# Residual/FFN-in phase: the low-part cut of `m` tile 1 moved from GpSimd to Vector and first FFN weight splits moved later on Vector, with extra TensorE matmuls in the gap before the last tile's results

A Trainium2 kernel in raw Bass, reviewed for correctness before it was run.

## The reference

~~~python
import math
import jax
import jax.numpy as jnp
from jax import lax
import numpy as np
D_MODEL = 1024
BATCH = 1
SEQ = 1024
DEPTH = 1
GRID_W = 64
CTX_LEN = 256
EPS = 1e-6
ROPE_THETA = 10000.0
Q_BLOCK = 128
BRANCH_WIDTH = D_MODEL // 2
N_BRANCH = 3
DA_HEADS = 4
DA_V_DIM = BRANCH_WIDTH // DA_HEADS
DA_QK_DIM = DA_V_DIM // 2
POOL_WINDOWS = (2, 4, 8, 16)
POOL_GROUPS = 4
POOL_GROUP = BRANCH_WIDTH // POOL_GROUPS
WA_HEAD_DIM = 64
WA_HEADS = BRANCH_WIDTH // WA_HEAD_DIM
WA_KV_HEADS = 2
WA_GROUP = WA_HEADS // WA_KV_HEADS
WA_WINDOW = 128
WA_BLOCK = 128
D_FF = ((8 * D_MODEL + 3 * 256 - 1) // (3 * 256)) * 256
IN_SPLITS = (
    DA_HEADS * 2 * DA_QK_DIM,
    DA_HEADS * 2 * DA_QK_DIM,
    DA_HEADS * DA_V_DIM,
    BRANCH_WIDTH,
    WA_HEADS * WA_HEAD_DIM,
    WA_KV_HEADS * WA_HEAD_DIM,
    WA_KV_HEADS * WA_HEAD_DIM,
    N_BRANCH * D_MODEL,
)
IN_WIDTH = (3 * DA_HEADS * 2 * DA_QK_DIM - DA_HEADS * 2 * DA_QK_DIM + DA_HEADS * DA_V_DIM
            + BRANCH_WIDTH + WA_HEADS * WA_HEAD_DIM + 2 * WA_KV_HEADS * WA_HEAD_DIM
            + N_BRANCH * D_MODEL)
kernel_name = 'hybrid_diffattn_pool_swa_adaln_block'
def rms_norm(x, g):
    xf = x.astype(jnp.float32)
    y = xf * lax.rsqrt(jnp.mean(xf * xf, axis=-1, keepdims=True) + EPS)
    return (y * g.astype(jnp.float32)).astype(x.dtype)
def modulate(x, g, shift, scale):
    return rms_norm(x, g) * (1 + scale) + shift
def axial_rope_tables(n, dim):
    rows = n // GRID_W
    row = jnp.repeat(jnp.arange(rows, dtype=jnp.float32), GRID_W)
    col = jnp.tile(jnp.arange(GRID_W, dtype=jnp.float32), rows)
    n_freq = dim // 4
    inv = ROPE_THETA ** (-jnp.arange(n_freq, dtype=jnp.float32) / n_freq)
    ang = jnp.concatenate([row[:, None] * inv, col[:, None] * inv], axis=-1)
    return jnp.cos(ang), jnp.sin(ang)
def apply_rope(x, cos, sin):
    shp = (cos.shape[0],) + (1,) * (x.ndim - 3) + (cos.shape[1],)
    cs = cos.reshape(shp).astype(x.dtype)
    sn = sin.reshape(shp).astype(x.dtype)
    x1 = x[..., 0::2]
    x2 = x[..., 1::2]
    return jnp.stack([x1 * cs - x2 * sn, x1 * sn + x2 * cs], axis=-1).reshape(x.shape)
def split_mixer_inputs(z):
    b, n = z.shape[:2]
    parts = []
    start = 0
    for w in IN_SPLITS:
        parts.append(z[..., start:start + w])
        start += w
    qa, ka, va, u, qw, kw, vw, gates = parts
    return (qa.reshape(b, n, DA_HEADS, 2, DA_QK_DIM),
            ka.reshape(b, n, DA_HEADS, 2, DA_QK_DIM),
            va.reshape(b, n, DA_HEADS, DA_V_DIM),
            u,
            qw.reshape(b, n, WA_HEADS, WA_HEAD_DIM),
            kw.reshape(b, n, WA_KV_HEADS, WA_HEAD_DIM),
            vw.reshape(b, n, WA_KV_HEADS, WA_HEAD_DIM),
            gates)
def diff_attention(q, k, v, lam, g_sub, lam_init):
    b, nq = q.shape[:2]
    nb = nq // Q_BLOCK
    qb = q.reshape((b, nb, Q_BLOCK) + q.shape[2:]).swapaxes(0, 1)
    scale = DA_QK_DIM ** -0.5
    def one(qblk):
        s = jnp.einsum('bqhsd,bkhsd->bhsqk', qblk, k).astype(jnp.float32) * scale
        p = jax.nn.softmax(s, axis=-1)
        a = p[:, :, 0] - lam * p[:, :, 1]
        return jnp.einsum('bhqk,bkhe->bqhe', a.astype(v.dtype), v)
    o = lax.map(one, qb).swapaxes(0, 1).reshape(b, nq, DA_HEADS, DA_V_DIM)
    o = rms_norm(o, g_sub) * (1 - lam_init)
    return o.reshape(b, nq, DA_HEADS * DA_V_DIM)
def multiscale_pool(u, w_pool, pool_scale):
    b, n, _ = u.shape
    uf = u.reshape(b, n, POOL_GROUPS, POOL_GROUP).astype(jnp.float32)
    csum = jnp.concatenate([jnp.zeros((b, 1, POOL_GROUPS, POOL_GROUP), jnp.float32),
                            lax.cumsum(uf, axis=1)], axis=1)
    w = jnp.array(POOL_WINDOWS, dtype=jnp.int32)
    t = jnp.arange(n, dtype=jnp.int32)[:, None]
    lo = jnp.clip(t - w // 2, 0, n)
    hi = jnp.clip(t + w - w // 2, 0, n)
    grp = jnp.arange(POOL_GROUPS)[None, :]
    wsum = csum[:, hi, grp] - csum[:, lo, grp]
    count = (hi - lo).astype(jnp.float32)[..., None]
    pooled = (wsum / count - uf).astype(u.dtype)
    y = jnp.einsum('bngc,gcd->bngd', pooled, w_pool).reshape(b, n, BRANCH_WIDTH)
    return y * pool_scale
def sink_softmax(s, sink):
    sk = sink.astype(jnp.float32)[:, :, None, None]
    m = jnp.maximum(jnp.max(s, axis=-1, keepdims=True), sk)
    e = jnp.exp(s - m)
    return e / (jnp.sum(e, axis=-1, keepdims=True) + jnp.exp(sk - m))
def window_sink_attention(q, k, v, kc, vc, sink):
    b, n = q.shape[:2]
    nb = n // WA_BLOCK
    pad = ((0, 0), (WA_BLOCK, WA_BLOCK), (0, 0), (0, 0))
    kp = jnp.pad(k, pad)
    vp = jnp.pad(v, pad)
    qb = q.reshape(b, nb, WA_BLOCK, WA_KV_HEADS, WA_GROUP, WA_HEAD_DIM).swapaxes(0, 1)
    sink_g = sink.reshape(WA_KV_HEADS, WA_GROUP)
    scale = WA_HEAD_DIM ** -0.5
    band = 3 * WA_BLOCK
    rel = jnp.arange(band)[None, :] - WA_BLOCK - jnp.arange(WA_BLOCK)[:, None]
    band_ok = jnp.abs(rel) <= WA_WINDOW
    def one(args):
        i, qblk = args
        kb = lax.dynamic_slice_in_dim(kp, i * WA_BLOCK, band, axis=1)
        vb = lax.dynamic_slice_in_dim(vp, i * WA_BLOCK, band, axis=1)
        kpos = (i - 1) * WA_BLOCK + jnp.arange(band)
        ok = band_ok & ((kpos >= 0) & (kpos < n))[None, :]
        s_band = jnp.einsum('bqkgd,bjkd->bkgqj', qblk, kb).astype(jnp.float32) * scale
        s_band = jnp.where(ok, s_band, -jnp.inf)
        s_ctx = jnp.einsum('bqkgd,bjkd->bkgqj', qblk, kc).astype(jnp.float32) * scale
        p = sink_softmax(jnp.concatenate([s_band, s_ctx], axis=-1), sink_g)
        vv = jnp.concatenate([vb, vc], axis=1)
        return jnp.einsum('bkgqj,bjkd->bqkgd', p.astype(v.dtype), vv)
    o = lax.map(one, (jnp.arange(nb, dtype=jnp.int32), qb))
    return o.swapaxes(0, 1).reshape(b, n, WA_HEADS * WA_HEAD_DIM)
def context_sink_attention(q, k, v, sink):
    b, n = q.shape[:2]
    qg = q.reshape(b, n, WA_KV_HEADS, WA_GROUP, WA_HEAD_DIM)
    s = jnp.einsum('bqkgd,bjkd->bkgqj', qg, k).astype(jnp.float32) * WA_HEAD_DIM ** -0.5
    p = sink_softmax(s, sink.reshape(WA_KV_HEADS, WA_GROUP))
    o = jnp.einsum('bkgqj,bjkd->bqkgd', p.astype(v.dtype), v)
    return o.reshape(b, n, WA_HEADS * WA_HEAD_DIM)
def merge_branches(ya, yb, yc, gates, w_branch, w_out):
    b, n = gates.shape[:2]
    g = jax.nn.sigmoid(gates.reshape(b, n, N_BRANCH, D_MODEL))
    m = (g[:, :, 0] * (ya @ w_branch[0]) + g[:, :, 1] * (yb @ w_branch[1])
         + g[:, :, 2] * (yc @ w_branch[2]))
    return m @ w_out
def swiglu(h, w_in, w_out):
    gate, up = jnp.split(h @ w_in, 2, axis=-1)
    return (jax.nn.silu(gate) * up) @ w_out
def setup_inputs(seed: int = 0) -> dict:
    key = jax.random.key(seed)
    ks = jax.random.split(key, 17)
    def nrm(k, shape, s):
        return jax.random.normal(k, shape, jnp.float32) * s
    return {
        'x': nrm(ks[0], (BATCH, SEQ, D_MODEL), 1.0),
        'c': nrm(ks[1], (BATCH, D_MODEL), 1.0),
        'ctx': nrm(ks[2], (BATCH, CTX_LEN, D_MODEL), 1.0),
        'c_ctx': nrm(ks[3], (D_MODEL,), 1.0),
        'w_ada': nrm(ks[4], (DEPTH, D_MODEL, 6 * D_MODEL), 0.5 * D_MODEL ** -0.5),
        'b_ada': nrm(ks[5], (DEPTH, 6 * D_MODEL), 0.02),
        'norm_g': 1.0 + nrm(ks[6], (DEPTH, 4, D_MODEL), 0.02),
        'w_in': nrm(ks[7], (DEPTH, D_MODEL, IN_WIDTH), D_MODEL ** -0.5),
        'da_lambda': nrm(ks[8], (DEPTH, 4, DA_QK_DIM), 0.1),
        'da_subln_g': 1.0 + nrm(ks[9], (DEPTH, DA_V_DIM), 0.02),
        'pool_w': nrm(ks[10], (DEPTH, POOL_GROUPS, POOL_GROUP, POOL_GROUP), POOL_GROUP ** -0.5),
        'pool_scale': 1.0 + nrm(ks[11], (DEPTH, BRANCH_WIDTH), 0.02),
        'wa_sink': nrm(ks[12], (DEPTH, WA_HEADS), 0.5),
        'w_branch': nrm(ks[13], (DEPTH, N_BRANCH, BRANCH_WIDTH, D_MODEL), BRANCH_WIDTH ** -0.5),
        'w_out': nrm(ks[14], (DEPTH, D_MODEL, D_MODEL), D_MODEL ** -0.5),
        'w_ffn_in': nrm(ks[15], (DEPTH, D_MODEL, 2 * D_FF), D_MODEL ** -0.5),
        'w_ffn_out': nrm(ks[16], (DEPTH, D_FF, D_MODEL), D_FF ** -0.5),
    }
def reference(x, c, ctx, c_ctx, w_ada, b_ada, norm_g, w_in, da_lambda, da_subln_g,
              pool_w, pool_scale, wa_sink, w_branch, w_out, w_ffn_in, w_ffn_out):
    n = x.shape[1]
    cos_a, sin_a = axial_rope_tables(n, DA_QK_DIM)
    cos_w, sin_w = axial_rope_tables(n, WA_HEAD_DIM)
    xc = ctx
    for l in range(DEPTH):
        mod_x = jnp.split((jax.nn.silu(c) @ w_ada[l] + b_ada[l])[:, None, :], 6, axis=-1)
        mod_c = jnp.split((jax.nn.silu(c_ctx) @ w_ada[l] + b_ada[l])[None, None, :], 6, axis=-1)
        lam_init = 0.8 - 0.6 * math.exp(-0.3 * l)
        lp = da_lambda[l].astype(jnp.float32)
        lam = jnp.exp(jnp.sum(lp[0] * lp[1])) - jnp.exp(jnp.sum(lp[2] * lp[3])) + lam_init
        hc = modulate(xc, norm_g[l, 0], mod_c[0], mod_c[1])
        qac, kac, vac, uc, qwc, kwc, vwc, gatec = split_mixer_inputs(hc @ w_in[l])
        h = modulate(x, norm_g[l, 0], mod_x[0], mod_x[1])
        qa, ka, va, u, qw, kw, vw, gate = split_mixer_inputs(h @ w_in[l])
        qa = apply_rope(qa, cos_a, sin_a)
        ka = apply_rope(ka, cos_a, sin_a)
        qw = apply_rope(qw, cos_w, sin_w)
        kw = apply_rope(kw, cos_w, sin_w)
        ya = diff_attention(qa, jnp.concatenate([ka, kac], axis=1),
                            jnp.concatenate([va, vac], axis=1), lam, da_subln_g[l], lam_init)
        yb = multiscale_pool(u, pool_w[l], pool_scale[l])
        yc = window_sink_attention(qw, kw, vw, kwc, vwc, wa_sink[l])
        mix = merge_branches(ya, yb, yc, gate, w_branch[l], w_out[l])
        x = x + mod_x[2] * rms_norm(mix, norm_g[l, 1])
        h2 = modulate(x, norm_g[l, 2], mod_x[3], mod_x[4])
        x = x + mod_x[5] * rms_norm(swiglu(h2, w_ffn_in[l], w_ffn_out[l]), norm_g[l, 3])
        if l < DEPTH - 1:
            yac = diff_attention(qac, kac, vac, lam, da_subln_g[l], lam_init)
            ybc = multiscale_pool(uc, pool_w[l], pool_scale[l])
            ycc = context_sink_attention(qwc, kwc, vwc, wa_sink[l])
            mixc = merge_branches(yac, ybc, ycc, gatec, w_branch[l], w_out[l])
            xc = xc + mod_c[2] * rms_norm(mixc, norm_g[l, 1])
            h2c = modulate(xc, norm_g[l, 2], mod_c[3], mod_c[4])
            xc = xc + mod_c[5] * rms_norm(swiglu(h2c, w_ffn_in[l], w_ffn_out[l]), norm_g[l, 3])
    return x
_drawn_inputs = setup_inputs
def setup_inputs(seed=0):
    import zlib
    import numpy as np
    out = dict(_drawn_inputs(seed))
    spreads = {}
    factors = {'norm_g': 4.145, 'da_lambda': 5.024, 'da_subln_g': 8.0, 'pool_scale': 8.0, 'wa_sink': 8.0}
    for name, (base, spread) in spreads.items():
        noise = np.random.default_rng([zlib.crc32(name.encode()), seed]).standard_normal(out[name].shape)
        drawn = base * np.exp(spread * noise) if base else spread * noise
        out[name] = jnp.asarray(drawn.astype(out[name].dtype))
    for name, factor in factors.items():
        out[name] = (out[name] * factor).astype(out[name].dtype)
    return out
~~~

## The kernel before

This version passed the check below.

Parts that the change does not touch are left out, as marked.

~~~python
import math
from contextlib import ExitStack
import numpy as np
import concourse.bass as bass
from concourse import mybir
F32 = mybir.dt.float32
F32R = mybir.dt.float32r
BF16 = mybir.dt.bfloat16
ALU = mybir.AluOpType
ACT = mybir.ActivationFunctionType
AX = mybir.AxisListType
P = 128
D = 1024
SEQ = 1024
CTX = 256
TOK = SEQ + CTX
KC = D // P
TL = SEQ // P
TT = TOK // P
HALF = 512
NH = SEQ // HALF
GRID_W = 64
EPS = 1e-6
ROPE_THETA = 10000.0
HD = 64
DA_HEADS = 4
DA_V = 128
WA_HEADS = 8
WA_KV = 2
WA_GROUP = WA_HEADS // WA_KV
BW = 512
BC = BW // P
POOL_WINDOWS = (2, 4, 8, 16)
D_FF = ((8 * D + 3 * 256 - 1) // (3 * 256)) * 256
FC = D_FF // P
LAM_INIT = 0.8 - 0.6 * math.exp(-0.3 * 0)
SCALE = HD ** -0.5
MASKED = -1e30
GW = 3 * P
UNITS = 6
KH = KC // 2
# ... lines 42 to 65 left out
def overlay(nc, skip, name, shape, dtype=F32, side="left"):
    with ExitStack() as held:
        if skip:
            held.enter_context(nc.sbuf_tensor(f"{name}_skip", [P, skip], F32, side=side))
        return held.enter_context(nc.sbuf_tensor(name, shape, dtype, side=side))
def mixer_in(nc, sem, block, banks, io, keep):
    h_hi, h_lo, ident, neg_lam, sub_g = (keep[n] for n in ("h_hi", "h_lo", "ident", "neg_lam", "sub_g"))
    room = keep["room"][:]
    ADA, ADA_BUFS = 2 * KC, 8
    GROUP = 32
    GROUPS = P // GROUP
    VW = 5 * HD
    PRODUCTS = 7
    UN = [(c, k) for c in range(3) for k in range(KC)]
    CH = [range(0, 4), range(4, 8), range(8, 10)]
    PAIRS = "ggrgrururgrgr" + "g" * 7
    NP = len(PAIRS)
# ... lines 83 to 85 left out
    with ExitStack() as ctx:
        sb = lambda n, s, d=F32: ctx.enter_context(nc.sbuf_tensor(n, s, d))
# ... lines 88 to 123 left out
        MOVING = [B11, T1, T3, B21, T2, B22, T4]
# ... lines 125 to 128 left out
        SWAP = [d ^ 1 for d in range(32)]
        LATE = [14, 15, 16, 17]
# ... lines 131 to 173 left out
        SPREAD = {2: {6: 8, 7: 9}, 3: {1: 10, 2: 11, 3: 12, 4: 13, 6: 14, 7: 15},
# ... lines 175 to 300 left out
        def _(pe):
# ... lines 302 to 309 left out
            def turn_rows(k):
                pe.wait_ge(row_ready, k + 1)
                for j in range(2):
                    mm = pe.matmul(row_bank(k)[:, 2 * P + 2 * j:2 * P + 2 * j + 2], rows[:, k % 2, j * P:(j + 1) * P], fold[:],
                                   start=True, stop=True)
                mm.then_inc(row_turned, 1)
            def keep_busy(count):
                for _ in range(count):
                    pe.matmul(banks[0][:, 0:P], ost[:, 0, 0:P], ost[:, 0, P:2 * P], start=True, stop=True)
            def conditioning(k):
                if k >= 2:
# ... lines 321 to 389 left out
            BANK = (0, 2, 3, 0, 1, 2, 3)
            ONTO = (3, 5, 6)
# ... lines 392 to 413 left out
        SUMS = {1: 2, 2: 1, 4: 3, 5: 4}
# ... lines 415 to 929 left out
HEAD_DMAS = 7
# ... lines 931 to 955 left out
def diff(nc, sem, block, banks, io, keep):
    psum, ident, neg_lam, o, ss = keep["psum"], keep["ident"], keep["neg_lam"], keep["o"], keep["o_ss"]
    TILES = DA_HEADS * TL
    LAG_TURN, LAG_AV = 2, 3
    COLS = [(0, HALF), (HALF, HALF), (2 * HALF, TOK - 2 * HALF)]
    with ExitStack() as ctx:
        sb = lambda n, s, d=F32: ctx.enter_context(nc.sbuf_tensor(n, s, d))
        RING_P = 3
# ... lines 964 to 977 left out
        PAD = max(POOL_WINDOWS) // 2
        WW = SEQ + 2 * PAD
        G, PIECES = len(POOL_WINDOWS), 2 * KC
# ... lines 981 to 995 left out
        RING = ("low", "high", "last")
        KEYS = {"low": range(0, 4), "high": range(4, 8), "last": range(8, TT)}
        STEPS = TILES + LAG_AV
# ... lines 999 to 1088 left out
        def _(pe):
# ... lines 1090 to 1093 left out
            def scores(i, s):
# ... lines 1095 to 1105 left out
                for c, (c0, w) in enumerate(COLS):
                    out = banks[3 * s + c][:, 0:w]
                    pe.matmul(out, q, k_st[j][:, s, c0:c0 + w], start=True, stop=False)
                    mm = pe.matmul(out, q, k_sw[j][:, s, c0:c0 + w], start=False, stop=True)
                mm.then_inc(sc_done[s], 1)
            def turn(t, i, what):
# ... lines 1112 to 1143 left out
        def _(act):
            def exp(i, s):
                N = i
# ... lines 1147 to 1244 left out
def window(nc, sem, block, banks, io, keep):
    psum, ident, y_hi, y_lo = keep["psum"], keep["ident"], keep["y_hi"], keep["y_lo"]
    o_da, ss, sub_g = keep["o"], keep["o_ss"], keep["sub_g"]
    KU = 2 * TL
    UN = WA_KV * KU
    BAND = 3 * P
    KEYS = CTX + BAND
    GROUPS = 2 * BC
    DA_STEPS = [9 + 3 * g for g in range(GROUPS)]
    POOL_STEPS = [7 + 3 * g for g in range(GROUPS)]
    ROW_STEPS = (4, 5, 5, 6)
    with ExitStack() as ctx:
        sb = lambda n, s, d=F32: ctx.enter_context(nc.sbuf_tensor(n, s, d))
# ... lines 1258 to 1306 left out
        STEPS = UN + 3
        LAST = UN - 1
        POOL_FROM = 9
        COND_STEPS = (0, 1)
# ... lines 1311 to 1373 left out
        def _(pe):
# ... lines 1375 to 1378 left out
            def scores(u):
# ... lines 1380 to 1391 left out
                for s in range(2):
# ... lines 1393 to 1399 left out
                    keys = (kc1[:, 0, :], kc1[:, 1, :]) if kv else (k_st[:, 0:CTX], k_sw[:, 0:CTX])
                    pe.matmul(banks[2 * s][:, CTX:HALF], q, keys[0], start=True, stop=False)
                    pe.matmul(banks[2 * s][:, CTX:HALF], q, keys[1], start=False, stop=True)
                    out, cols = banks[2 * s + 1][:, 0:width], slice(band * P, band * P + width)
                    pe.matmul(out, q, k_st[:, cols], start=True, stop=False)
                    pe.matmul(out, q, k_sw[:, cols], start=False, stop=False)
                    sides = slice(0, 3, 2)
                    if width == BAND:
                        mm = pe.matmul(out.rearrange("p (a n) -> p a n", n=P)[:, sides, :], ident_r[:],
                                       mask_r[:].rearrange("p (a n) -> p a n", n=P)[:, sides, :], start=False, stop=True)
                    else:
                        m0 = (band - 2 - (blk - 1)) * P
                        mm = pe.matmul(out, ident_r[:], mask_r[:, m0:m0 + width], start=False, stop=True)
                    mm.then_inc(sc_done[s], 1)
            def turn(u):
# ... lines 1415 to 1446 left out
            def pool_product(g):
# ... lines 1448 to 1450 left out
                weight = [w[:, g // NH, :] for w in (pw_hi, pw_lo)]
                parts_product(pe, bank, weight, (y_part(y_hi, 1, g), y_part(y_lo, 1, g)), True, True).then_inc(turned[b], 1)
            def row_sum(n):
                if n == 0:
                    pe.wait_ge(ones_ready, 1)
                    pe.wait_ge(*att["late"])
                b, bank = use("row", n)
                pe.matmul(bank, ones, late_rows[:, n * HALF:(n + 1) * HALF], start=True, stop=True).then_inc(turned[b], 1)
            def cond_sums(part):
                b, bank = use("cond", part)
# ... lines 1461 to 1463 left out
                for n in range(KC):
                    mm = pe.matmul(bank[:, n:n + 1], keep["stage"][part][:, n * P:(n + 1) * P], one[:], start=True, stop=True)
                mm.then_inc(turned[b], 1)
            pe.wait_ge(*att["cleared"])
# ... lines 1468 to 1725 left out
def merge_first(nc, sem, banks, keep):
    w0_hi, w0_lo = keep["w0_parts"]
    y_hi, y_lo = keep["y_hi"], keep["y_lo"]
    first = {"hi": sem("mg_w0_hi"), "lo": sem("mg_w0_lo"), "acc": sem("mg_acc")}
    def product(pe, i, ks=range(BC)):
        pe.wait_ge(first["lo"], i + 1)
        for k in ks:
            mm = wide_product(pe, [banks[2 * i + n] for n in range(NH)], (w0_hi[:, i, k, :], w0_lo[:, i, k, :]),
                              [(y_hi[i][:, k, n * HALF:(n + 1) * HALF], y_lo[i][:, k, n * HALF:(n + 1) * HALF])
                               for n in range(NH)], k == 0, k == BC - 1)
# ... lines 1736 to 1741 left out
    def lo(pool, i):
        pool.wait_ge(first["hi"], i + 1)
        pool.tensor_tensor(w0_lo[:, i], keep["b_raw"][0][:, i], w0_hi[:, i].bitcast(F32), ALU.subtract).then_inc(first["lo"], 1)
    first["product"], first["act"], first["pool"] = product, hi, lo
    keep["merge_first"] = first
def merge(nc, sem, block, banks, io, keep):
    y_hi, y_lo, m = keep["y_hi"], keep["y_lo"], keep["m"]
    psum, first, done = keep["psum"], keep["merge_first"], keep["branches"]
    with ExitStack() as ctx:
        sb = lambda n, s, d=F32: ctx.enter_context(nc.sbuf_tensor(n, s, d))
# ... lines 1752 to 1833 left out
def residual_ffn_in(nc, sem, block, banks, io, keep):
    psum, ident, m, h2, b1_hi, b1_lo = (keep[n] for n in ("psum", "ident", "m", "h2", "b1_hi", "b1_lo"))
    A2, B2, row = keep["A2"], keep["B2"], keep["gate_row"]
    FH = TL // 2
    PRODUCTS = 7
    LAST = TL - 1
    stage = keep["stage"]
    with ExitStack() as ctx:
        sb = lambda n, s, d=F32: ctx.enter_context(nc.sbuf_tensor(n, s, d))
        w_in = keep["o_in"] + [sem(f"rs_w_in{j}") for j in range(2, 6)]
        before, passed, m_first = keep["merge"], sem("rs_passed"), sem("rs_m_first")
        FIRST = (0, 1, 5, 6, 2, 3, 4, 7)
        PLACE = {0: 0, 1: 1, 5: 2, 6: 3, 2: 4, 3: 5, 4: 0, 7: 1}
        chunk_at = lambda k: FIRST.index(k) + 1
        with ExitStack() as first:
            fb = lambda n, s, d=F32: first.enter_context(nc.sbuf_tensor(n, s, d))
# ... lines 1850 to 1852 left out
            ss, rs = fb("o_ss", [P, 2, 2]), fb("o_rs", [P, 2, 2])
        m_hi, m_lo = keep["cut_hi"], keep["cut_lo"]
        w_raw = [w[:] for w in stage] + [keep["o_raw"][:, j, :] for j in range(4)]
        x_in, x_out = ([sem(f"rs_{n}{j}") for j in range(2)] for n in ("x_in", "x_out"))
        w_hi_ready, w_lo_ready, m_hi_ready, m_lo_ready = (sem(f"rs_{n}") for n in ("w_hi", "w_lo", "m_hi", "m_lo"))
        acc_done, ss_ready, mean_ready, root_ready, taken = (sem(f"rs_{n}") for n in ("acc", "ss", "mean", "root", "taken"))
        x_ready, xn_ready, turned, full_ready, h_ready, sums_done, dve = (
            sem(f"rs_{n}") for n in ("x", "xn", "turned", "full", "h", "sums", "dve"))
        chunk_done, part_hi, part_lo, t2_sum, t4_sum = (sem(f"rs_{n}") for n in ("chunk", "part_hi", "part_lo", "t2_sum", "t4_sum"))
        s3 = sb("i_s3", [P, KH, P])
        own_hi, own_lo = sb("i_hi", [P, 3, KH, P], F32R), sb("i_lo", [P, 3, KH, P], F32R)
# ... lines 1864 to 1868 left out
        i_in = keep["i_in"]
        f_hi = [m_hi[0][:, 0:KH], own_hi[:, 0], own_hi[:, 1], m_hi[0][:, KH:KC], m_hi[1][:, 0:KH], m_hi[1][:, KH:KC], own_hi[:, 2]]
        f_lo = [m_lo[0][:, 0:KH], own_lo[:, 0], own_lo[:, 1], m_lo[0][:, KH:KC], m_lo[1][:, 0:KH], m_lo[1][:, KH:KC], own_lo[:, 2]]
        parts = keep["m_parts"]
        t1_part, t3_part = ((parts[:, 0, n], parts[:, 1, n]) for n in range(2))
        t2_part, b22_part, t4_part = ((t_hi[:, n], t_lo[:, n]) for n in (T2, B22, T4))
        b11_part, b21_part = ((b1_hi[:, a:a + KH, :], b1_lo[:, a:a + KH, :]) for a in (0, KH))
        MOVING = [b11_part, t1_part, t3_part, b21_part, t2_part, b22_part, t4_part]
        src = {T2: h2[:, 0:KH, 0:HALF], B22: h2[:, KH:KC, HALF:SEQ], T4: h2[:, KH:KC, 0:HALF]}
        t1, u2 = row[:, 0:HALF], row[:, HALF:SEQ]
        out = [h2[:, 2 * j:2 * j + 2, HALF:SEQ] for j in range(2)]
        fw_hi_ready, fw_lo_ready, s_ready, prod_done, t1_ready, p5_ready, z_ready, u2_ready, fx_ready, silu_ready, f_ready, fdve = (
            sem(f"fi_{n}") for n in ("w_hi", "w_lo", "s", "acc", "t1", "p5", "z", "u2", "x", "silu", "f", "dve"))
        w0_hi, w0_lo, prod0 = sem("fi_w0_hi"), sem("fi_w0_lo"), sem("fi_acc0")
        W0 = (6, 1, 2, 4, 5)
        ORDER0 = (0, 3, 1, 2, 4, 6, 5)
        w0_at = lambda i: W0.index(i) + 1
        prod0_at = lambda i: ORDER0.index(i) + 1
        t_hi_ready = [sem(f"fi_t_hi_{n}") for n in ("T2", "B22", "T4")]
# ... lines 1888 to 1918 left out
        def _(sp):
# ... lines 1920 to 1932 left out
            for t in range(TL):
# ... lines 1934 to 1937 left out
                if t:
                    sp.wait_ge(x_ready, t)
                    sp.dma_start(io["x_mid"][t - 1], x[(t - 1) % 2][:]).then_inc(x_out[(t - 1) % 2], 16)
            sp.wait_ge(chunk_done, 6)
            for j in range(2):
                sp.dma_start(raw[1][j], w_ff[1, j]).then_inc(i_in[1], 16)
# ... lines 1944 to 1947 left out
            def step(p, q):
                if q:
                    sp.wait_ge(fw_lo_ready, p * PRODUCTS + PRODUCTS)
                else:
                    sp.wait_ge(m_lo_ready, TL + 1)
                    sp.wait_ge(w0_lo, len(W0))
                for j in range(2):
                    sp.dma_start(raw[q % 2][j], w_ff[p + 2, j]).then_inc(i_in[q % 2], 16)
# ... lines 1956 to 1980 left out
        def _(pe):
            BANK = (0, 2, 3, 0, 1, 2, 3)
            ONTO = (3, 5, 6)
# ... lines 1984 to 1986 left out
                    pe.wait_ge(full_ready, KC * (t - 1))
                else:
                    pe.wait_ge(*before["banks"][2 + t])
                for k in range(KC):
                    mm = pe.transpose(turned_x(t, k), xn[:, k * P:(k + 1) * P], ident[:])
                mm.then_inc(turned, 1)
            def product(i, q, ready=lambda k: None):
                mh, ml = MOVING[i]
                for k in range(KH):
                    ready(k)
                    mm = parts_product(pe, banks[4 * (q % 2) + BANK[i]], (f_hi[i][:, k, :], f_lo[i][:, k, :]),
                                       (mh[:, k, :], ml[:, k, :]), k == 0 and i not in ONTO, k == KH - 1, i in ONTO)
                return mm
            pe.wait_ge(*before["cleared"])
            pe.sem_inc(passed, 1)
            for t in range(TL):
                if t == 0:
                    pe.wait_ge(m_first, 2)
                else:
                    pe.wait_ge(m_lo_ready, t + 1)
                if t < 2:
                    pe.wait_ge(*before["banks"][t])
                else:
                    pe.wait_ge(taken, t - 1)
                for k in FIRST if t == 0 else range(KC):
                    if t == 0:
                        pe.wait_ge(w_lo_ready, chunk_at(k))
                        if k == KC - 1:
                            pe.wait_ge(m_lo_ready, 1)
                    for n in range(NH):
                        mm = parts_product(pe, banks[2 * (t % 2) + n], (m_hi[t % 2][:, k, :], m_lo[t % 2][:, k, :]),
                                           (w_hi[:, k, n * HALF:(n + 1) * HALF], w_lo[:, k, n * HALF:(n + 1) * HALF]),
                                           k == 0, k == KC - 1)
                    if t == LAST and k < KC - 1:
                        mm.then_inc(chunk_done, 1)
                mm.then_inc(acc_done, 1)
                if t:
                    turn(t - 1)
            pe.wait_ge(m_lo_ready, TL + 1)
            pe.wait_ge(taken, TL - 1)
            pe.wait_ge(h_ready, FH)
            product(0, 0).then_inc(prod0, 1)
            pe.wait_ge(t1_ready, 1)
            product(3, 0).then_inc(prod0, 1)
            turn(LAST)
            pe.wait_ge(fw_lo_ready, PRODUCTS + 1)
            pe.wait_ge(full_ready, KC * LAST)
            mm = product(0, 1)
            pe.wait_ge(w0_lo, w0_at(1))
            pe.wait_ge(part_lo, 2 * FH - 1)
            pe.wait_ge(taken, TL)
            product(1, 0).then_inc(prod0, 1)
            pe.wait_ge(w0_lo, w0_at(2))
            pe.wait_ge(part_lo, 2 * FH)
            product(2, 0).then_inc(prod0, 1)
            pe.wait_ge(w0_lo, w0_at(4))
            pe.wait_ge(t_lo_ready[T2], 1)
            product(4, 0, lambda k: pe.wait_ge(t2b_lo_ready, k // 2 + 1)).then_inc(prod0, 1)
            pe.wait_ge(w0_lo, w0_at(6))
            pe.wait_ge(z_ready, 1)
            product(6, 0, lambda k: pe.wait_ge(t_lo_ready[T4], k + 1)).then_inc(prod0, 1)
            pe.wait_ge(w0_lo, w0_at(5))
            product(5, 0, lambda k: pe.wait_ge(t_lo_ready[B22], k + 1)).then_inc(prod0, 1)
            pe.wait_ge(prod0, PRODUCTS)
            pe.sem_inc(prod_done, PRODUCTS + 1)
            pe.wait_ge(full_ready, KC * TL)
            def step(p, q):
                for i in range(1 if q == 1 else 0, PRODUCTS):
                    pe.wait_ge(fw_lo_ready, p * PRODUCTS + i + 1)
                    if i == 0:
                        pe.wait_ge(f_ready, p * 2 + 2)
                    if i == 3:
                        pe.wait_ge(t1_ready, p + 1)
                    if i == 5:
                        pe.wait_ge(z_ready, p + 1)
                    product(i, q).then_inc(prod_done, 1)
            step(1, 1)
            step(2, 2)
            with pe.Fori(1, FC // 2 - 1) as it:
                for j in range(2):
                    step(it * 2 + (1 + j), 3 + j)
            step(FC - 1, FC - 1)
        @block.scalar
        def _(act):
            def cut_m(t):
                if t >= 2:
                    act.wait_ge(acc_done, t - 1)
                act.activation(m_hi[t % 2][:], m[:, :, t * P:(t + 1) * P], ACT.Copy).then_inc(m_hi_ready, 1)
            def square(t):
                act.wait_ge(acc_done, t + 1)
# ... lines 2077 to 2093 left out
            def cut_ff():
                act.wait_ge(acc_done, LAST)
                act.wait_ge(i_in[0], 32)
                act.activation(m_hi[0][:], raw[0][0], ACT.Copy).then_inc(m_hi_ready, 1)
            def t1_hi(t):
                if t == FH:
                    act.wait_ge(m_lo_ready, TL)
                act.wait_ge(sums_done, 2 * (t - FH) + 1)
                act.activation(t1_part[0][:, :, first_half(t)], h2[:, 0:KH, first_half(t)], ACT.Copy).then_inc(part_hi, 1)
# ... lines 2103 to 2105 left out
            def first_weight_hi(i):
                if sums(i):
                    act.wait_ge(s_ready, sums(i))
                act.activation(f_hi[i], source(0, i), ACT.Copy).then_inc(w0_hi, 1)
            def weight_hi(p, q, i):
                n = p * PRODUCTS + i
# ... lines 2112 to 2117 left out
                else:
                    act.wait_ge(prod_done, n - PRODUCTS + 1)
                act.activation(f_hi[i], source(q, i), ACT.Copy).then_inc(fw_hi_ready, 1)
            def t_part_hi(n, ks, at):
                act.activation(t_hi[:, n, ks, at], src[n][:, ks, at], ACT.Copy).then_inc(t_hi_ready[n], 1)
# ... lines 2123 to 2125 left out
            for k in FIRST:
                if k == FIRST[2]:
                    act.wait_ge(*before["branch0"])
                    act.wait_ge(*before["early_rows"])
                    act.activation(m_hi[0][:, 0:KC - 1, :], m[:, 0:KC - 1, 0:P], ACT.Copy).then_inc(m_first, 1)
                if k == KC - 1:
                    act.wait_ge(*before["products"])
                act.wait_ge(w_in[PLACE[k]], 16 if k in FIRST[:6] else 32)
                act.activation(w_hi[:, k, :], w_raw[PLACE[k]], ACT.Copy).then_inc(w_hi_ready, 1)
            act.sem_inc(m_hi_ready, 1)
            act.wait_ge(*before["rows"])
            cut_m(1)
            for t in range(LAST):
# ... lines 2139 to 2146 left out
                if FH <= t - 1:
                    t1_hi(t - 1)
                    t3_hi(t - 1)
            act.wait_ge(chunk_done, 2)
            first_weight_hi(6)
            first_weight_hi(1)
# ... lines 2153 to 2232 left out
        @block.gpsimd
        def _(pool):
            def cut_m(t):
                pool.wait_ge(m_hi_ready, t + 1)
                nc.gpsimd.tensor_tensor(m_lo[t % 2][:], m[:, :, t * P:(t + 1) * P], m_hi[t % 2][:].bitcast(F32),
                                        ALU.subtract).then_inc(m_lo_ready, 1)
            def half_sums(t):
                a, b = first_half(t), second_half(t)
                if t == FH:
                    pool.wait_ge(h_ready, FH)
                pool.wait_ge(full_ready, KC * t + KH)
                nc.gpsimd.tensor_tensor(h2[:, 0:KH, a], h2[:, 0:KH, b], h2[:, 0:KH, a], ALU.subtract).then_inc(sums_done, 1)
                pool.wait_ge(sums_done, 2 * (t - FH) + 1)
                pool.wait_ge(full_ready, KC * (t + 1))
                nc.gpsimd.tensor_tensor(h2[:, 0:KH, b], h2[:, KH:KC, b], h2[:, 0:KH, b], ALU.subtract).then_inc(sums_done, 1)
                if t == LAST - 1:
                    pool.sem_inc(fw_lo_ready, PRODUCTS)
                    weight_lo(1, 1, 0)
            def weight_lo(p, q, i):
                pool.wait_ge(fw_hi_ready, p * PRODUCTS + i + 1)
                pool.tensor_tensor(f_lo[i], source(q, i), f_hi[i].bitcast(F32), ALU.subtract).then_inc(fw_lo_ready, 1)
            def step(p, q):
                if q == FC - 1:
                    early["f"](pool, 0)
                    early["f"](pool, 1)
                    return
                for i in range(PRODUCTS):
                    weight_lo(p + 1, q + 1, i)
            def weight_low(k):
                pool.wait_ge(w_hi_ready, chunk_at(k))
                pool.wait_ge(w_lo_ready, chunk_at(k) - 1)
                pool.tensor_tensor(w_lo[:, k, :], w_raw[PLACE[k]], w_hi[:, k, :].bitcast(F32), ALU.subtract).then_inc(w_lo_ready, 1)
            pool.sem_inc(passed, 1)
            pool.wait_ge(*before["tile6"])
            weight_low(0)
            weight_low(1)
            pool.wait_ge(m_first, 1)
            pool.tensor_tensor(m_lo[0][:, 0:KC - 1, :], m[:, 0:KC - 1, 0:P], m_hi[0][:, 0:KC - 1, :].bitcast(F32),
                               ALU.subtract).then_inc(m_first, 1)
            pool.wait_ge(*before["early_rows"])
            weight_low(5)
            weight_low(6)
            pool.wait_ge(m_lo_ready, 1)
            for t in range(1, TL):
                cut_m(t)
            half_sums(FH)
            pool.wait_ge(m_hi_ready, TL + 1)
            nc.gpsimd.tensor_tensor(m_lo[0][:], raw[0][0], m_hi[0][:].bitcast(F32), ALU.subtract).then_inc(m_lo_ready, 1)
            half_sums(FH + 1)
            pool.wait_ge(w0_lo, 3)
            for n, part, whole in ((0, t1_part, first_half), (1, t3_part, second_half)):
                pool.wait_ge(part_hi, 2 + n + 1)
                pool.wait_ge(part_lo, 2 + n)
                pool.tensor_tensor(part[1][:, :, first_half(FH + 1)], h2[:, 0:KH, whole(FH + 1)],
                                   part[0][:, :, first_half(FH + 1)].bitcast(F32), ALU.subtract).then_inc(part_lo, 1)
            near, beyond = first_half(FH + 1), second_half(FH + 1)
            pool.wait_ge(part_lo, 3)
            pool.wait_ge(t2_sum, 1)
            pool.tensor_tensor(src[T2][:, :, near], h2[:, KH:KC, beyond], src[T2][:, :, near], ALU.subtract).then_inc(t2_sum, 1)
            half_sums(FH + 2)
            pool.wait_ge(t2_sum, 2)
            pool.wait_ge(t4_sum, 1)
            pool.tensor_tensor(src[T4][:, :, near], src[T4][:, :, near], src[T2][:, :, near], ALU.subtract).then_inc(t4_sum, 1)
            for i in range(1, PRODUCTS):
                weight_lo(1, 1, i)
            pairs(pool, step)
        @block.vector
        def _(v):
            ch = Chain(v, dve)
            def h_parts(t):
                v.wait_ge(full_ready, KC * (t + 1))
                at = (slice(None), slice(None), slice(t * P, (t + 1) * P))
                ch.link(v.tensor_copy(b1_hi[at], h2[at]))
                v.tensor_tensor(b1_lo[at], h2[at], b1_hi[at].bitcast(F32), ALU.subtract).then_inc(h_ready, 1)
            def part_lower(t, n):
                a = first_half(t)
                part, whole = ((t1_part, h2[:, 0:KH, a]), (t3_part, h2[:, 0:KH, second_half(t)]))[n]
                v.wait_ge(part_hi, 2 * (t - FH) + n + 1)
                v.tensor_tensor(part[1][:, :, a], whole, part[0][:, :, a].bitcast(F32), ALU.subtract).then_inc(part_lo, 1)
            def second_sum(at, beyond, count):
                v.tensor_tensor(src[T2][:, :, at], h2[:, KH:KC, beyond], src[T2][:, :, at], ALU.subtract).then_inc(t2_sum, 1)
            def fourth_sum(at, count):
                v.wait_ge(t2_sum, count)
                v.tensor_tensor(src[T4][:, :, at], src[T4][:, :, at], src[T2][:, :, at], ALU.subtract).then_inc(t4_sum, 1)
            def first_weight_lo(i):
                v.wait_ge(w0_hi, w0_at(i))
                v.tensor_tensor(f_lo[i], source(0, i), f_hi[i].bitcast(F32), ALU.subtract).then_inc(w0_lo, 1)
            def s13(p, q):
                gate, up = raw[q % 2]
                v.wait_ge(i_in[q % 2], (p - q % 2) * 16 + 32)
                if q == 1:
                    v.wait_ge(w0_lo, w0_at(2))
                elif q:
                    v.wait_ge(fw_lo_ready, p * PRODUCTS - 4)
                else:
                    v.wait_ge(chunk_done, 1)
                v.tensor_tensor(s3[:], gate[:, 0:KH], up[:, 0:KH], ALU.subtract).then_inc(s_ready, 1)
                v.wait_ge(s_ready, p * 4 + 1)
                v.tensor_tensor(up[:, 0:KH], up[:, 0:KH], up[:, KH:KC], ALU.add).then_inc(s_ready, 1)
            def s2(p, q):
                gate, up = raw[q % 2]
                if q:
                    v.wait_ge(fw_lo_ready, p * PRODUCTS + 1)
                else:
                    v.wait_ge(m_lo_ready, TL + 1)
                v.wait_ge(s_ready, p * 4 + 2)
                v.tensor_tensor(gate[:, 0:KH], up[:, 0:KH], gate[:, 0:KH], ALU.subtract).then_inc(s_ready, 1)
            def s4(p, q):
                gate, up = raw[q % 2]
                if q:
                    v.wait_ge(fw_lo_ready, p * PRODUCTS + 4)
                v.wait_ge(s_ready, p * 4 + 3)
                v.tensor_tensor(gate[:, KH:KC], gate[:, KH:KC], gate[:, 0:KH], ALU.subtract).then_inc(s_ready, 1)
            v.wait_ge(*before["cleared"])
            v.sem_inc(passed, 1)
            ch.link(v.tensor_copy(m_hi[0][:, KC - 1, :], m[:, KC - 1, 0:P]))
            v.tensor_tensor(m_lo[0][:, KC - 1, :], m[:, KC - 1, 0:P], m_hi[0][:, KC - 1, :].bitcast(F32), ALU.subtract)\
             .then_inc(m_lo_ready, 1)
            for k in FIRST[4:]:
                v.wait_ge(w_hi_ready, chunk_at(k))
                v.wait_ge(w_lo_ready, chunk_at(k) - 1)
                v.tensor_tensor(w_lo[:, k, :], w_raw[PLACE[k]], w_hi[:, k, :].bitcast(F32), ALU.subtract).then_inc(w_lo_ready, 1)
            for t in range(TL):
                acc = psum[:, 2 * (t % 2) * HALF:2 * (t % 2 + 1) * HALF]
                root = lambda i: rs[:, t % 2, i:i + 1]
                v.wait_ge(ss_ready, 2 * t + 1)
                v.tensor_scalar(ss[:, t % 2, 0:1], ss[:, t % 2, 0:1], 1.0 / D, EPS, ALU.mult, ALU.add).then_inc(mean_ready, 1)
                v.wait_ge(root_ready, 2 * t + 1)
                ch.link(v.reciprocal(root(0), root(0)))
                if t:
                    v.wait_ge(turned, t)
                ch.link(v.scalar_tensor_tensor(out=xn[:], in0=acc, scalar=root(0), in1=row[:], op0=ALU.mult, op1=ALU.mult))
                v.sem_inc(taken, 1)
                v.wait_ge(x_in[t % 2], 16 * (t // 2 + 1))
                v.tensor_tensor(x[t % 2][:], x[t % 2][:], xn[:], ALU.add).then_inc(x_ready, 1)
                if t == LAST:
                    first_weight_lo(4)
                v.wait_ge(ss_ready, 2 * t + 2)
                v.tensor_scalar(ss[:, t % 2, 1:2], ss[:, t % 2, 1:2], 1.0 / D, EPS, ALU.mult, ALU.add).then_inc(mean_ready, 1)
                v.wait_ge(root_ready, 2 * t + 2)
                ch.link(v.reciprocal(root(1), root(1)))
                v.wait_ge(x_ready, t + 1)
                v.tensor_scalar(xn[:], x[t % 2][:], root(1), None, ALU.mult).then_inc(xn_ready, 1)
                if t == LAST:
                    first_weight_lo(5)
                if 1 <= t <= FH:
                    h_parts(t - 1)
                if t == LAST - 1:
                    s13(0, 0)
                    s2(0, 0)
                    s4(0, 0)
                    v.wait_ge(chunk_done, 4)
                    for i in W0[:3]:
                        first_weight_lo(i)
                if t == FH + 1:
                    for n in range(2):
                        part_lower(FH, n)
                    v.wait_ge(part_lo, 1)
                    v.wait_ge(h_ready, FH)
                    second_sum(first_half(FH), second_half(FH), 0)
                    fourth_sum(first_half(FH), 1)
            far, beyond = slice(HALF // 2, HALF), slice(SEQ - HALF // 2, SEQ)
            v.wait_ge(part_lo, 4)
            part_lower(LAST - 1, 0)
            v.wait_ge(turned, TL)
            for k in range(KC // 2, KC):
                v.tensor_scalar(h2[:, k, LAST * P:TL * P], turned_x(LAST, k), A2[:, k:k + 1], B2[:, k:k + 1], ALU.mult,
                                ALU.add).then_inc(full_ready, 1)
            a, b = first_half(LAST), second_half(LAST)
            v.wait_ge(full_ready, KC * TL)
            v.wait_ge(sums_done, 2 * (FH - 1))
            v.tensor_tensor(h2[:, 0:KH, a], h2[:, 0:KH, b], h2[:, 0:KH, a], ALU.subtract).then_inc(sums_done, 1)
            v.wait_ge(sums_done, 2 * FH - 1)
            v.tensor_tensor(h2[:, 0:KH, b], h2[:, KH:KC, b], h2[:, 0:KH, b], ALU.subtract).then_inc(sums_done, 1)
            part_lower(LAST - 1, 1)
            part_lower(LAST, 0)
            part_lower(LAST, 1)
            v.wait_ge(part_lo, 2 * FH - 1)
            v.wait_ge(t2_sum, 2)
            second_sum(far, beyond, FH)
            def t_part_lo(n, ks, at, hi, done):
                v.wait_ge(t_hi_ready[n], hi)
                v.tensor_tensor(t_lo[:, n, ks, at], src[n][:, ks, at], t_hi[:, n, ks, at].bitcast(F32), ALU.subtract).then_inc(done, 1)
            v.wait_ge(t4_sum, 2)
            fourth_sum(far, FH - 1)
            t_part_lo(T2, slice(0, KH), slice(0, HALF // 2), 1, t_lo_ready[T2])
            for n in range(2):
                t_part_lo(T2, slice(2 * n, 2 * n + 2), far, 2, t2b_lo_ready)
            for j in range(2):
                v.wait_ge(x_out[j], 16 * TL // 2)
            t_part_lo(T4, 0, slice(0, HALF), 1, t_lo_ready[T4])
            t_part_lo(T4, 1, slice(0, HALF), 2, t_lo_ready[T4])
            def read_early(p, q):
                b = 4 * (q % 2)
                if q:
                    v.wait_ge(prod_done, p * PRODUCTS + 3)
# ... lines 2429 to 2439 left out
            def finish(p, q, ch):
# ... lines 2441 to 2455 left out
                for n, part in enumerate((o[:, 0, :], z[:])):
                    v.wait_ge(silu_ready, p * 2 + n + 1)
                    v.tensor_tensor(o[:, n, :], g[n][:], part, ALU.mult).then_inc(f_ready, 1)
            def even_sum(j, later=True):
                if later:
                    v.wait_ge(fs_out, j * 16)
# ... lines 2462 to 2507 left out
PRODUCT_STEPS = FC // 2
STEPS = 7 * PRODUCT_STEPS
RING, F_RAWS, W_RAWS, SECONDS = 6, 4, 6, 4
P1, P5, P6, P3, P2, P7, P4 = range(7)
W_MAIN = {P1: ("even", 0), P5: ("odd", 1), P3: ("odd", 1), P2: ("odd", 0)}
W_SECOND = {P1: ("even", 1), P3: ("even", 1)}
SUMMED = (P1, P5, P3, P2)
SUMS_OF = {P5: P1, P6: P5, P7: P3, P4: P2}
SUM_LAG = 2
# ... lines 2517 to 2523 left out
def ffn_out_buffers(nc, sem, io, keep):
    SLOT, FIRST = 4 * HALF, KH
    T = TL // 2
    b = {"slots": [overlay(nc, SLOT * j, f"u_slot{j}", [P, 4, HALF], F32R, "right") for j in range(4)]}
    with ExitStack() as ctx:
        sb = lambda n, s, d=F32: ctx.enter_context(nc.sbuf_tensor(n, s, d))
# ... lines 2530 to 2536 left out
        b["junk"], b["ss"] = sb("u_junk", [P, D], BF16), sb("u_ss", [P, 12])
    for n in ("w_hi", "w_lo", "f_hi", "f_lo", "acc_k", "acc", "w_sum"):
        b[n + "_sem"] = sem(f"fo_{n}")
    stage, w_in, second_in = keep["stage"], keep["u_in"], [sem(f"fo_second{n}") for n in range(SECONDS)]
# ... lines 2541 to 2621 left out
def ffn_out(nc, sem, block, banks, io, keep):
    T, AHEAD = TL // 2, 4
# ... lines 2624 to 2632 left out
    X, Y = banks[0:T], banks[T:2 * T]
    left, right = (lambda rows, t: rows[:, t, 0:HALF]), (lambda rows, t: rows[:, t, HALF:D])
    row_of = lambda n: io["out"][n * P:(n + 1) * P, :]
    LAST_PARTS = (slice(HALF, D), slice(0, HALF))
# ... lines 2637 to 2662 left out
    def _(pe):
        BANKS = {P1: X, P5: Y, P6: X, P3: Y, P2: Y, P7: X, P4: X}
        ONTO = (P6, P3, P7, P4)
        READ = {P6: (copied, T), P3: (copied, 2 * T), P7: (copied, 3 * T)}
# ... lines 2667 to 2743 left out
    def _(v):
# ... lines 2745 to 2757 left out
        LOWER = {5: (lower, 0), 6: (lower_out, 0), 7: (lower, 1), 8: (lower_out, 1), 9: (lower, 2), 11: (lower_out, 2),
# ... lines 2759 to 2801 left out
def tables():
# ... lines 2803 to 2805 left out
    col = np.tile(np.arange(GRID_W, dtype=f), rows)
# ... lines 2807 to 2812 left out
    turn = lambda a: np.ascontiguousarray(np.tile(a.T, (2, 1)))
# ... lines 2814 to 2846 left out
SCRATCH = {"qk": [13, 2, P, TOK], "u": [BC, P, SEQ], "late": [P, 2 * D], "vals": [DA_HEADS + 1, TT, P, P],
           "gates": [3, KC, P, SEQ], "f": [FC, P, SEQ], "fs": [FC // 2, P, 4, HALF], "x_mid": [TL, P, D], "late_row": [1, D]}
def program(nc, io, upto=99):
    with ExitStack() as ctx:
        lasting = lambda name: ctx.enter_context(nc.semaphore(name))
        taken = []
        def sem(name):
            taken.append(nc.alloc_semaphore(name=name))
            return taken[-1]
        tensor = lambda stack, n, s, d=F32, side="left": stack.enter_context(nc.sbuf_tensor(n, s, d, side=side))
        psum = ctx.enter_context(nc.psum_tensor("psum", [P, 8 * HALF], F32))
# ... lines 2858 to 2863 left out
        ROOM = 2 * SEQ + 4 * TOK + TT * P
# ... lines 2865 to 2905 left out
        keep["b_in"] = [lasting(f"b_in{j}") for j in range(2)]
        if True:
            keep["b_raw"] = [tensor(ys, f"b_raw{j}", [P, 3, BC, P]) for j in range(2)]
            for j, part in enumerate(("hi", "lo")):
# ... lines 2910 to 2941 left out
def kernel(**inputs):
# ... lines 2943 to 2947 left out
    io = {k: nc.dram_tensor(f"in_{k}", a.shape, mybir.dt.from_np(a.dtype), kind="ExternalInput").ap()
          for k, a in laid.items()}
    for k, shape in SCRATCH.items():
        io[k] = nc.dram_tensor(f"{k}_dram", shape, F32, kind="Internal").ap()
    io["out"] = nc.dram_tensor("out", [SEQ, D], F32, kind="ExternalOutput").ap()
# ... lines 2953 to 2956 left out
~~~

## The change

The change shortens the hand-over from the residual product to the first FFN-in products. Vector takes over the low part of `m` tile 1, so GpSimd starts at tile 2. The low parts of the first FFN weights move from Vector's tile 6 trip to its tile 7 trip, so Vector reaches the last tile sooner and GpSimd no longer waits for them. Eight extra matmuls into the idle bank 1 keep TensorE busy while it waits for `t1_ready`.

~~~diff
--- before.py
+++ after.py
@@ -2025,8 +2025,10 @@
             pe.wait_ge(m_lo_ready, TL + 1)
             pe.wait_ge(taken, TL - 1)
             pe.wait_ge(h_ready, FH)
             product(0, 0).then_inc(prod0, 1)
+            for k in range(2 * KH):
+                pe.matmul(banks[1], f_hi[0][:, k % KH, :], b11_part[0][:, k % KH, :], start=True, stop=True)
             pe.wait_ge(t1_ready, 1)
             product(3, 0).then_inc(prod0, 1)
             turn(LAST)
             pe.wait_ge(fw_lo_ready, PRODUCTS + 1)
@@ -2271,16 +2273,15 @@
                                ALU.subtract).then_inc(m_first, 1)
             pool.wait_ge(*before["early_rows"])
             weight_low(5)
             weight_low(6)
-            pool.wait_ge(m_lo_ready, 1)
-            for t in range(1, TL):
+            pool.wait_ge(m_lo_ready, 2)
+            for t in range(2, TL):
                 cut_m(t)
             half_sums(FH)
             pool.wait_ge(m_hi_ready, TL + 1)
             nc.gpsimd.tensor_tensor(m_lo[0][:], raw[0][0], m_hi[0][:].bitcast(F32), ALU.subtract).then_inc(m_lo_ready, 1)
             half_sums(FH + 1)
-            pool.wait_ge(w0_lo, 3)
             for n, part, whole in ((0, t1_part, first_half), (1, t3_part, second_half)):
                 pool.wait_ge(part_hi, 2 + n + 1)
                 pool.wait_ge(part_lo, 2 + n)
                 pool.tensor_tensor(part[1][:, :, first_half(FH + 1)], h2[:, 0:KH, whole(FH + 1)],
@@ -2351,8 +2352,10 @@
             for k in FIRST[4:]:
                 v.wait_ge(w_hi_ready, chunk_at(k))
                 v.wait_ge(w_lo_ready, chunk_at(k) - 1)
                 v.tensor_tensor(w_lo[:, k, :], w_raw[PLACE[k]], w_hi[:, k, :].bitcast(F32), ALU.subtract).then_inc(w_lo_ready, 1)
+            v.wait_ge(m_hi_ready, 2)
+            v.tensor_tensor(m_lo[1][:], m[:, :, P:2 * P], m_hi[1][:].bitcast(F32), ALU.subtract).then_inc(m_lo_ready, 1)
             for t in range(TL):
                 acc = psum[:, 2 * (t % 2) * HALF:2 * (t % 2 + 1) * HALF]
                 root = lambda i: rs[:, t % 2, i:i + 1]
                 v.wait_ge(ss_ready, 2 * t + 1)
@@ -2365,26 +2368,25 @@
                 v.sem_inc(taken, 1)
                 v.wait_ge(x_in[t % 2], 16 * (t // 2 + 1))
                 v.tensor_tensor(x[t % 2][:], x[t % 2][:], xn[:], ALU.add).then_inc(x_ready, 1)
                 if t == LAST:
-                    first_weight_lo(4)
+                    for i in W0[:2]:
+                        first_weight_lo(i)
                 v.wait_ge(ss_ready, 2 * t + 2)
                 v.tensor_scalar(ss[:, t % 2, 1:2], ss[:, t % 2, 1:2], 1.0 / D, EPS, ALU.mult, ALU.add).then_inc(mean_ready, 1)
                 v.wait_ge(root_ready, 2 * t + 2)
                 ch.link(v.reciprocal(root(1), root(1)))
                 v.wait_ge(x_ready, t + 1)
                 v.tensor_scalar(xn[:], x[t % 2][:], root(1), None, ALU.mult).then_inc(xn_ready, 1)
                 if t == LAST:
-                    first_weight_lo(5)
+                    for i in W0[2:]:
+                        first_weight_lo(i)
                 if 1 <= t <= FH:
                     h_parts(t - 1)
                 if t == LAST - 1:
                     s13(0, 0)
                     s2(0, 0)
                     s4(0, 0)
-                    v.wait_ge(chunk_done, 4)
-                    for i in W0[:3]:
-                        first_weight_lo(i)
                 if t == FH + 1:
                     for n in range(2):
                         part_lower(FH, n)
                     v.wait_ge(part_lo, 1)
~~~

## The check

The check is the build for the chip, then a run in the instruction-level simulator with its race detector on. The run must end, and the outputs must be finite and agree with the reference within bounds. The ways it can end:

A. it passes
B. a data race: two accesses to the same memory (SBUF, PSUM or DRAM) that nothing orders, a PSUM bank conflict among them
C. a semaphore race: a wait that different increments can meet, or an increment or clear that is not ordered with a wait and can change what the wait sees
D. deadlock or hang: instructions wait on each other for ever, whether the build finds the cycle, the simulator stops, or the run times out
E. NaN or inf turns up in an output or on the way
F. wrong values: finite, but they differ from the reference by more than the check allows
G. a read of memory that was never written or still holds another tile's data, or an access out of bounds
H. the build refuses the kernel: no space, an operand or instruction that the hardware rules do not allow, or a check of the builder such as low-precision accumulation
I. the chip stops the program with an error

## The review, before the run

**`m_lo_ready`, tile 1.** Vector's chunk-7 cut makes it 1, and the new `m_lo[1]` subtraction makes it 2. GpSimd waits for 2, then `cut_m(2..7)` brings it to 8 and the cut of `raw[0][0]` to 9 = TL+1. TensorE's waits of `t + 1` and TL+1 still match, and the two incrementing engines are ordered.
- `v.wait_ge(m_hi_ready, 2)` is met by ACT's bare `sem_inc` plus `cut_m(1)`. That path passes `before["products"]` and `before["rows"]`, so Vector inherits the ordering for `m` and the cut buffers.
- `m_hi[1]` is rewritten only after `acc_done >= 2`. TensorE reaches that after waiting for `m_lo_ready` 2, so Vector's read is covered.
- There is no cycle. GpSimd's `weight_low(0,1,5,6)` precede its wait, and no shown ACT wait before `cut_m(1)` needs a later Vector step.

**`w0_lo` order.** It is still 6, 1, 2, 4, 5, now all at t = 7. TensorE's waits by `w0_at` and SP's wait for 5 still hold.

**Dropped `chunk_done` wait.** `own_lo` appears to reuse the space of the `w_hi`/`w_lo` chunks, which would be why `chunk_done, 4` was there. At t = 7 Vector has already passed `ss_ready` 15. That follows ACT's `square(7)`, which waits for `acc_done` 8, issued after every chunk read. Safe.

**Dropped GpSimd wait for `w0_lo` 3.** The `t1_part`/`t3_part` writes keep `part_hi` 3 and 4 and `part_lo` 2 and 3. The T2 sum keeps `part_lo` 3 and `t2_sum` 1. `half_sums` keeps its own `full_ready` and `sums_done` waits. Safe.

**Extra matmuls, output.** Bank 1 last held tile 6, and `taken >= TL - 1` follows its readers. Tile 7 sits in banks 2 and 3, and the transposes appear to sit in banks 4 to 7. The later `product(4, 0)` opens bank 1 with start=True, so the junk sums are discarded. Shapes and dtypes match `product(0, 0)`: [128,128] stationary and [128,512] moving.

**Extra matmuls, moving operand.** `b11_part[0]` was finished before `h_ready` reached FH, and nothing shown rewrites it.

**Extra matmuls, stationary operand: least trust.** They read `f_hi[0]`, which is `m_hi[0][:, 0:KH]`, after `product(0, 0).then_inc(prod0, 1)`. That increment is the release of this buffer.
- ACT's `weight_hi(1, 1, 0)` refills the same bytes with the next step's weight: `act.activation(f_hi[i], source(q, i), ACT.Copy).then_inc(fw_hi_ready, 1)`.
- It must run before `product(0, 1)`, because TensorE waits for `fw_lo_ready` PRODUCTS+1 = 8. GpSimd's `weight_lo(1, 1, 0)` supplies that after `fw_hi_ready` 8.
- It cannot wait on `prod_done`, which is first raised after `product(0, 1)`. The matching wait is `prod0 >= prod0_at(0)`, which is 1. That guard is in omitted lines, but `prod0_at` has no visible use and fits there.
- The eight extra reads come after `prod0` becomes 1 and raise no semaphore of their own. The first later TensorE signal is `prod0` 2, from `product(3, 0)`, and then `turned` TL.
- `t1_ready` gives no help, because TensorE waits for it only after the extra reads.

ACT's write is therefore ordered after these reads only if ACT has already waited for `turned` TL before `weight_hi(1, 1, 0)`. The early `weight_lo(1, 1, 0)` inside `half_sums(LAST - 1)`, and `product(0, 1)` issued right after `turn(LAST)`, suggest that ACT writes this weight earlier, in the wait for the last tile. In that case SBUF has an unordered read and write. Results stay right, because the bank 1 sums are thrown away, so only the race detector would object.

A: 0.31, B: 0.59, C: 0.02, D: 0.03, E: 0.01, F: 0.02, G: 0.01, H: 0.01, I: 0.00
Forecast: B

## The result

The version failed with a data race.

~~~text
RaceCondition: Single-core race (core 0)
WRITE(cut_hi0) without proper synchronization with prior op READ(cut_hi0) which is PE instruction #5671, but this WRITE is only synchronized with PE instructions through #5666.
Prior Instruction I-13507 :  PE Matmult out=[dt.float32@psum_set+512:[[4096, 128], [1, 512]]] in=[dt.float32r@b1_hi_set:[[4096, 128], [1, 512]], dt.float32r@cut_hi0_set:[[1024, 128], [1, 128]]] start_tensor_calc=True stop_tensor_calc=True tile_size=(128, 128) tile_position=(0, 0) 
Current Instruction I-14351 : ACT Activation wait:S[fi_acc0]>=1 out=[dt.float32r@cut_hi0_set:[[1024, 128], [1, 512]]] in=[dt.float32@i_raw_set:[[2048, 128], [1, 512]], 0, 1, 0] func=ActivationFunctionType.Copy  update:S[fi_w_hi]++1
~~~

## The repair

A later version passed the same check. Against the failing version:

~~~diff
--- before.py
+++ after.py
@@ -2021,19 +2021,19 @@
                         mm.then_inc(chunk_done, 1)
                 mm.then_inc(acc_done, 1)
                 if t:
                     turn(t - 1)
             pe.wait_ge(m_lo_ready, TL + 1)
             pe.wait_ge(taken, TL - 1)
             pe.wait_ge(h_ready, FH)
             product(0, 0).then_inc(prod0, 1)
             for k in range(2 * KH):
-                pe.matmul(banks[1], f_hi[0][:, k % KH, :], b11_part[0][:, k % KH, :], start=True, stop=True)
+                pe.matmul(banks[1], f_hi[3][:, k % KH, :], b11_part[0][:, k % KH, :], start=True, stop=True)
             pe.wait_ge(t1_ready, 1)
             product(3, 0).then_inc(prod0, 1)
             turn(LAST)
             pe.wait_ge(fw_lo_ready, PRODUCTS + 1)
             pe.wait_ge(full_ready, KC * LAST)
             mm = product(0, 1)
             pe.wait_ge(w0_lo, w0_at(1))
             pe.wait_ge(part_lo, 2 * FH - 1)
             pe.wait_ge(taken, TL)
~~~

## Why

The fault is in the two added TensorE lines, which read a buffer just after its release was posted:

- `product(0, 0).then_inc(prod0, 1)` is the last real use of `f_hi[0]` for weight step 0. Its increment tells ScalarE that the buffer may be refilled.
- `pe.matmul(banks[1], f_hi[0][:, k % KH, :], b11_part[0][:, k % KH, :], start=True, stop=True)` then reads `f_hi[0]` 2 * KH = 8 more times. These matmuls raise no semaphore.

`f_hi[0]` is `m_hi[0][:, 0:KH]`, and `m_hi` is `keep["cut_hi"]`. KH * P = 4 * 128 = 512 columns, which is the output pattern `[[1024, 128], [1, 512]]` of the write to `cut_hi0`.

**The writer.** The ScalarE instruction copies from `i_raw`, waits `S[fi_acc0]>=1` and updates `S[fi_w_hi]`. `fi_acc0` is `prod0` and `fi_w_hi` is `fw_hi_ready`. So it is the refill of `f_hi[0]`, `weight_hi(1, 1, 0)`. The value 1 is what `prod0_at(0)` gives, since 0 stands first in `ORDER0`.

**Order of events.** TensorE finishes `product(0, 0)` and `prod0` becomes 1. ScalarE may now write all 512 columns while TensorE still runs the eight added matmuls. The next TensorE increment is `prod0` 2, from `product(3, 0)`, and ScalarE does not wait for it here. The message says so: the write is synchronized "only ... through #5666", and the conflicting read is #5671.

The numbers fit. If #5666 is the last matmul of `product(0, 0)`, the added ones are #5667 to #5674 and #5671 is k = 4. Its slice index is 4 % KH = 0. The reported operands `b1_hi_set` and `cut_hi0_set` indeed carry no offset, and the output `psum_set+512` is bank 1.

**The repair.** One line changes: the stationary operand becomes `f_hi[3]`, which is `m_hi[0][:, KH:KC]`, the other half of the same tensor.

- It is valid at that point. Weight 3 is not in `W0`; `cut_ff` fills it with weight 0 in one copy of `raw[0][0]`, and `pe.wait_ge(m_lo_ready, TL + 1)` covers both halves.
- Its release comes later. Weight 3's real product, `product(3, 0).then_inc(prod0, 1)`, follows the added matmuls in TensorE's program. The Trainium skill's page "TensorE: Matmul & The Clock Gate" states that matmuls complete in program order. A refill of `f_hi[3]` that waits for that product is therefore ordered after the added reads.

This is a cure: the added reads now lie before the release of the buffer they read, and no check was weakened. The later version passed the same check.

**Lines with no part in it.** The repair leaves these as they were: the move of the `m_lo[1]` subtraction to Vector, the new `m_lo_ready` count in GpSimd, the removed `pool.wait_ge(w0_lo, 3)`, the removed `v.wait_ge(chunk_done, 4)`, and the new places of `first_weight_lo`. The use of bank 1 and of `b11_part[0]` also stays.

**Not settled.** The ScalarE line that holds the wait for `prod0`, and the matching wait for weight 3, are in left-out lines. The first is known from the message; that a wait orders the refill of weight 3 is inferred from the passing run. Whether the failing version's outputs would have matched the reference is not run.

## On a chip

Probably only the checker objects. ScalarE could overwrite weights while the added matmuls read them, but their sums land in bank 1, and `product(4, 0)` later opens that bank with start=True, which by the Trainium skill's page "PSUM — Partial Sum Buffer" overwrites old data. This rests on that page and the code; nothing was run on a chip.

## The review in hindsight

The review was right. The deciding step was to treat `product(0, 0).then_inc(prod0, 1)` as the release of `f_hi[0]` and to note that the eight extra reads "come after `prod0` becomes 1 and raise no semaphore of their own".

It also worked out the guard without seeing it. `product(0, 1)` needs the refill, so the refill cannot wait for `prod_done`, which leaves `prod0` at 1. The message's `wait:S[fi_acc0]>=1` confirms this. It further predicted that the results would be thrown away and that only the race detector would object; nothing run contradicts that.

One small flaw: it wrote that the write is ordered "only if ACT has already waited for `turned` TL". A wait for `prod0` at 2, which it had just named as the first later signal, would have served too. The message excludes both, since ScalarE had seen TensorE only through #5666.

## What to carry to other kernels

When instructions are added only to keep an engine busy, check their operands as strictly as real ones: the detector judges the read even when the result is discarded. For each operand, find the increment that releases it and see whether the added read stands before or after that increment in the engine's program. In the passing version the stationary operand, `f_hi[3]`, still has its real use in a later instruction of the same engine, `product(3, 0)`. Check as well that each operand has been written by then, that every writer that refills it waits for that later release, and that the output lands where nothing is still needed.
